# A change to a kernel

A Trainium2 kernel in raw Bass. Each change is traced through the code before it is run; then its result is given, and at the end why.

## The inputs

From the reference program:

~~~python
D_MODEL = 2048
BATCH = 1
SEQ = 256
DEPTH = 1
MEM_LEN = 256
HEAD_DIM = 128
DIFF_HEADS = 8
DIFF_HALF = HEAD_DIM // 2
DIFF_WIDTH = DIFF_HEADS * HEAD_DIM
MOBA_HEADS = 8
MOBA_WIDTH = MOBA_HEADS * HEAD_DIM
D_MIX = DIFF_WIDTH + MOBA_WIDTH
IN_COLS = 3 * DIFF_WIDTH + 3 * MOBA_WIDTH + D_MIX
MOBA_BLOCK = 256
MOBA_TOPK = 3
MOBA_Q_CHUNK = 32
DENSE_Q_BLOCK = 128
MEM_HEADS = 4
MEM_WIDTH = MEM_HEADS * HEAD_DIM
EPS = 1e-6
SPLITS = [DIFF_WIDTH, 2 * DIFF_WIDTH, 3 * DIFF_WIDTH,
          3 * DIFF_WIDTH + MOBA_WIDTH, 3 * DIFF_WIDTH + 2 * MOBA_WIDTH,
          3 * DIFF_WIDTH + 3 * MOBA_WIDTH]
kernel_name = "hybrid_diffattn_moba_gated_memxattn"
_drawn_inputs = setup_inputs
def setup_inputs(seed: int = 0) -> dict:
    key = jax.random.key(seed)
    ks = jax.random.split(key, 16)
    f32 = jnp.float32
    def w(k, shape, fan_in):
        return jax.random.normal(k, shape, f32) * fan_in ** -0.5
    def gain(k, shape):
        return 1.0 + 0.02 * jax.random.normal(k, shape, f32)
    return {
        "x": jax.random.normal(ks[0], (BATCH, SEQ, D_MODEL), f32),
        "mem": jax.random.normal(ks[1], (BATCH, MEM_LEN, D_MODEL), f32),
        "norm_mix_g": gain(ks[2], (DEPTH, D_MODEL)),
        "w_in": w(ks[3], (DEPTH, D_MODEL, IN_COLS), D_MODEL),
        "lambda_q1": 0.1 * jax.random.normal(ks[4], (DEPTH, DIFF_HALF), f32),
        "lambda_k1": 0.1 * jax.random.normal(ks[5], (DEPTH, DIFF_HALF), f32),
        "lambda_q2": 0.1 * jax.random.normal(ks[6], (DEPTH, DIFF_HALF), f32),
        "lambda_k2": 0.1 * jax.random.normal(ks[7], (DEPTH, DIFF_HALF), f32),
        "subln_g": gain(ks[8], (DEPTH, HEAD_DIM)),
        "w_out": w(ks[9], (DEPTH, D_MIX, D_MODEL), D_MIX),
        "norm_mem_g": gain(ks[10], (DEPTH, D_MODEL)),
        "mem_norm_g": gain(ks[11], (DEPTH, D_MODEL)),
        "w_q_mem": w(ks[12], (DEPTH, D_MODEL, MEM_WIDTH), D_MODEL),
        "w_kv_mem": w(ks[13], (DEPTH, D_MODEL, 2 * MEM_WIDTH), D_MODEL),
        "w_o_mem": w(ks[14], (DEPTH, MEM_WIDTH, D_MODEL), MEM_WIDTH),
        "final_g": gain(ks[15], (D_MODEL,)),
    }
def setup_inputs(seed=0):
    import zlib
    import numpy as np
    out = dict(_drawn_inputs(seed))
    spreads = {}
    factors = {'norm_mix_g': 4.109,
     'lambda_k1': 5.593,
     'lambda_q2': 5.852,
     'subln_g': 8.0,
     'norm_mem_g': 8.0,
     'mem_norm_g': 8.0,
     'final_g': 2.744}
    for name, (base, spread) in spreads.items():
        noise = np.random.default_rng([zlib.crc32(name.encode()), seed]).standard_normal(out[name].shape)
        drawn = base * np.exp(spread * noise) if base else spread * noise
        out[name] = __import__('jax').numpy.asarray(drawn.astype(out[name].dtype))
    for name, factor in factors.items():
        out[name] = (out[name] * factor).astype(out[name].dtype)
    return out
~~~

## The kernel

This version passes the check below. Parts that the changes do not touch are left out, as marked.

~~~python
from contextlib import ExitStack
import concourse.bass as bass
from concourse import mybir
F32 = mybir.dt.float32
F32R = mybir.dt.float32r
I32 = mybir.dt.int32
U16 = mybir.dt.uint16
ACT = mybir.ActivationFunctionType
ALU = mybir.AluOpType
AX = mybir.AxisListType
P = 128
SEQ = 256
DM = 2048
NT = SEQ // P
KO = DM // P
COLS = 512
GK = 4
NG = KO // GK
# ... lines 19 to 21 left out
HALF_D = P // 2
PAIR_HALVES = 4 * NG
SPLITS = 4
# ... lines 25 to 32 left out
class Kind:
    def __init__(self, name, maps, scale, first_pair):
        self.name, self.maps, self.scale, self.first_pair = name, maps, scale, first_pair
        self.diff = maps == 2
# ... lines 37 to 58 stand in the diff
WARM_UP = (5, 4, 2)
QK_TURN_AT = 1
Y_TURN_AT = 6
# ... lines 62 to 69 left out
def done_at(what, n, g):
    return TAIL_HALF0 + 2 * (TAIL.index((what, n, g)) + 1)
# ... lines 72 to 75 left out
def program(nc, x, mem, norm_mix_g, w_in, lambda_q1, lambda_k1, lambda_q2, lambda_k2,
            subln_g, w_out, norm_mem_g, mem_norm_g, w_q_mem, w_kv_mem, w_o_mem, final_g, out):
    with ExitStack() as ctx:
        def sbuf(name, shape, dtype=F32):
            return ctx.enter_context(nc.sbuf_tensor(name, shape, dtype))
        def sem(name):
            return ctx.enter_context(nc.semaphore(name))
# ... lines 83 to 86 left out
        aT_hi, aT_lo = aT[:, :, 0, :], aT[:, :, 1, :]
        yT_hi = sbuf("yT_hi", [P, KO, SEQ], F32R)
        yT_lo = sbuf("yT_lo", [P, KO, SEQ], F32R)
        cT_hi = sbuf("cT_hi", [P, GK, SEQ], F32R)
        cT_lo = sbuf("cT_lo", [P, GK, SEQ], F32R)
        xs = sbuf("xs", [P, NT, DM])
        mems = sbuf("mems", [P, NT, DM])
        qT_hi = sbuf("qT_hi", [P, 2, SEQ], F32R)
        qT_lo = sbuf("qT_lo", [P, 2, SEQ], F32R)
        kT_parts = sbuf("kT_parts", [P, 2, 2, SEQ], F32R)
# ... lines 97 to 101 left out
        ident = sbuf("ident", [P, P])
# ... lines 103 to 111 left out
        def carve(tensor, start, *shape):
            size = 1
            for s in shape:
                size *= s
            flat = tensor[:, start:start + size]
            if len(shape) == 1:
                return flat, start + size
            names = "abcd"[:len(shape)]
            view = flat.rearrange(f"p ({' '.join(names)}) -> p {' '.join(names)}",
                                  **{n: s for n, s in zip(names, shape)})
            return view, start + size
        qkT_sb, at = carve(pool, 0, 4, SEQ)
        gate_sb, at = carve(pool, at, NT, 2 * P)
        sig_sb, at = carve(pool, at, NT, 2 * P)
        prob_sb, at = carve(pool, at, 2, 2, SEQ + P)
        y_sb, at = carve(pool, at, NT, 2 * P)
        junk, at = carve(pool, at, COLS)
        assert at <= 9 * COLS
        r_rows = y_sb[:, :, 0:P]
        junk_row, _ = carve(pool, 0, DM)
        lam_in, _ = carve(pool, DM, 4, HALF_D)
        lam_prod, _ = carve(pool, DM + 4 * HALF_D, 2, HALF_D)
        qm_sb, at = carve(pool, 0, NT, COLS)
        km_sb, at = carve(pool, at, NT, COLS)
        vm_sb = km_sb
        qmT_sb, at = carve(pool, at, 4, SEQ)
# ... lines 138 to 143 stand in the diff
        prob_planes, at = carve(mem_flat, 0, 2, SEQ + P)
        prob_planes = prob_planes.bitcast(U16)
        probT_planes, at = carve(mem_flat, at, 2, SEQ + P)
        probT_planes = probT_planes.bitcast(U16)
        qk_planes, at = carve(mem_flat, at, NT, COLS)
        qk_planes = qk_planes.bitcast(U16)
        qkT_planes, at = carve(mem_flat, at, NT, COLS)
        qkT_planes = qkT_planes.bitcast(U16)
        y_planes, at = carve(mem_flat, at, NT, 2 * P)
        y_planes = y_planes.bitcast(U16)
        assert at <= NT * DM
        block_planes, block_planesT = [], []
        for b in range(2):
            view, _ = carve(pool, b * 4 * COLS, NT, COLS)
            block_planes.append(view)
            view, _ = carve(pool, (b * 4 + 2) * COLS, NT, COLS)
            block_planesT.append(view)
        yT_planes = sig_sb.bitcast(U16)
        yT_sb = y_sb.rearrange("p t c -> p (t c)").rearrange("p (u s) -> p u s", s=SEQ)
        def columns(start, *shape):
            return carve(small, start, *shape)
# ... lines 165 to 192 left out
        r_mem, at = columns(at, NT)
# ... lines 194 to 206 left out
        ps = ctx.enter_context(nc.psum_tensor("ps", [P, 8, COLS], F32))
# ... lines 208 to 219 left out
        half_done = sem("half_done")
# ... lines 221 to 226 left out
        block_lo = sem("block_lo")
        turn_planes = sem("turn_planes")
        turn_landed = [[sem(f"turn_landed{b}{t}") for t in range(NT)] for b in range(2)]
# ... lines 230 to 235 stand in the diff
        r_q_ready = sem("r_q_ready")
        r_x_ready = sem("r_x_ready")
        lam_steps = sem("lam_steps")
# ... lines 239 to 275 left out
        x1_ready = sem("x1_ready")
        x1_summed = sem("x1_summed")
        r_x1_steps = sem("r_x1_steps")
        q_scale_ready = sem("q_scale_ready")
        qm_ready = sem("qm_ready")
# ... lines 281 to 287 stand in the diff
        max_m_ready = sem("max_m_ready")
        exp_m_ready = sem("exp_m_ready")
        inv_m_ready = sem("inv_m_ready")
# ... lines 291 to 305 left out
        in_slabs = w_in[0].rearrange("(h k p) (s c) -> h p k s c", k=GK // 2, p=P, c=HEADS * P)
        tail_groups = {"out": w_out[0].rearrange(rows, k=GK // 2, p=P),
                       "qm": w_q_mem[0].rearrange(rows, k=GK // 2, p=P),
                       "km": w_kv_mem[0].rearrange(rows, k=GK // 2, p=P),
                       "vm": w_kv_mem[0].rearrange(rows, k=GK // 2, p=P),
                       "wo": w_o_mem[0].rearrange(rows, k=GK // 2, p=P)}
# ... lines 312 to 324 stand in the diff
        block = ctx.enter_context(nc.Block())
        @block.sync
        def _(sp):
            SLABS = {("diff", 0): (0, 1), ("diff", 1): (2, 6), ("moba", 0): (3, 4), ("moba", 1): (5, 7)}
            def load_pair_half(kind, pair, local, n):
                wait(sp, lo_made, PAIR_HALVES * pair + n - RAW + 1)
                for part, slab in enumerate(SLABS[kind.name, n // (2 * NG)]):
                    sp.dma_start(w_raw[:, n % RAW, :, part * 2 * P:(part + 1) * 2 * P],
                                 in_slabs[n % (2 * NG)][:, :, slab, bass.ds(2 * P * local, 2 * P)]
                                 ).then_inc(half_loaded[n % RAW], 16)
            def load_x(n):
                a, b = X_PARTS[n]
                sp.dma_start(xs[:, :, a:b], x_tiles[:, :, a:b]).then_inc(x_loaded[n], 16)
            def turn_probabilities(a, u):
                sp.wait_ge(planes_ready, 2 * a + u + 1)
                sp.nop(nofuse=True)
                sp.dma_start_transpose(probT_planes[:, u].rearrange("p (i q) -> p i q", q=P), prob_planes[:, u]
                                       ).then_inc(planes_turned[u], 16)
            def turn_qk(a, t):
                sp.wait_ge(qk_planes_ready, 2 * a + t + 1)
                sp.nop(nofuse=True)
                sp.dma_start_transpose(qkT_planes[:, t].rearrange("p (i q) -> p i q", q=P), qk_planes[:, t]
                                       ).then_inc(qk_turned[t], 16)
            def turn_y(a):
                sp.wait_ge(y_planes_ready, a + 1)
# ... lines 350 to 361 left out
            for n in range(PAIR_HALVES):
# ... lines 363 to 365 left out
                if n == 5:
# ... lines 367 to 369 left out
                    sp.dma_start(gains[2 * KO:2 * KO + 1, :], subln_g).then_inc(gains_loaded, 16)
                if n == 6:
                    for i, vec in enumerate((lambda_q1, lambda_k1, lambda_q2, lambda_k2)):
                        sp.dma_start(lam_in[:, i], vec[0].partition_broadcast(P)).then_inc(lam_loaded, 16)
# ... lines 374 to 376 left out
            with sp.Fori(2, KIND_PAIRS) as j:
# ... lines 378 to 380 left out
            with sp.Fori(KIND_PAIRS, PAIRS) as j:
# ... lines 382 to 384 left out
            for i, (what, n, g, hf) in enumerate(STREAM):
                first_col = n * COLS + (COLS if what == "vm" else 0)
                sp.wait_ge(lo_made, TAIL_HALF0 + i - RAW + 1)
                for k in range(GK // 2):
                    sp.dma_start(w_raw[:, i % RAW, k], tail_groups[what][2 * g + hf][:, k, first_col:first_col + COLS]
# ... lines 390 to 392 left out
                for b in range(len(TURNS)):
                    for t in range(NT):
                        if i == TURN_SPLIT[b][t] + 9:
                            sp.wait_ge(turn_planes, NT * b + t + 1)
                            sp.dma_start_transpose(block_planesT[b % 2][:, t].bitcast(U16)
# ... lines 398 to 403 stand in the diff
            sp.wait_ge(lo_made, TAIL_HALF0 + WO_HALF0 + 2)
            sp.dma_start(final_gs, final_g.partition_broadcast(P)).then_inc(final_g_loaded, 16)
            sp.wait_ge(out_ready[0], 1)
            sp.dma_start(out_tiles[:, 0, :], result[:, 0, :]).then_inc(out_stored, 16)
            for i, (q, engine) in enumerate(((0, 0), (2, 1), (1, 0), (3, 1))):
                sp.wait_ge(out_ready[engine], (2, 1, 3, 2)[i])
                cols = slice(q * COLS, (q + 1) * COLS)
                sp.dma_start(out_tiles[:, 1, cols], result[:, 1, cols]).then_inc(out_stored, 16)
            sp.wait_ge(out_stored, 16 * 5)
        CONSTS = 2 + 2 * HEADS
        @block.gpsimd
        def _(pool_e):
            pool_e.memset(ident[:, :], 0.0).then_inc(ident_ready, 1)
# ... lines 417 to 420 left out
            pool_e.affine_select(out=ident[:, :], in_=ident[:, :], compare_op=ALU.not_equal, fill=1.0,
# ... lines 422 to 430 left out
        def _(pe):
            def half_group(half, slot, banks, hi, lo, k0, first, last):
# ... lines 433 to 447 left out
                m.then_inc(half_done, 1)
# ... lines 449 to 451 left out
            def transpose_block(b):
                source, n, bank = BLOCKS[b]
                rows_of = {"x": xs, "mem": mems, "x1": xs}[source]
                before = [c for c in range(b) if BLOCKS[c][2] == bank]
                if source == "x" and n > 0:
                    pe.wait_ge(x_loaded[n + 1], 16)
                if source == "mem":
                    pe.wait_ge(mem_loaded, 16)
                if source == "x1":
                    pe.wait_ge(x1_ready, NT * (n + 1))
                if before:
                    pe.wait_ge(block_lo, 2 * (before[-1] + 1))
                for i in range(2):
                    if source == "x" and n == 0:
                        pe.wait_ge(x_loaded[i], 16)
                    for k in range(2):
                        for t in range(NT):
                            col = n * COLS + (2 * i + k) * P
                            m = pe.transpose(ps[:, bank + i, (k * NT + t) * P:(k * NT + t + 1) * P],
                                             rows_of[:, t, col:col + P], ident[:, :])
                    m.then_inc(block_made, 1)
                    if source == "x" and n == 0:
                        keep_busy(WARM_UP[1 + i])
# ... lines 475 to 493 left out
            def attend_values(n, a, slots):
# ... lines 495 to 503 left out
                if n == slots.yT_made:
                    pe.wait_ge(y_ready, a + 1)
                    for u in range(2):
                        for t in range(NT):
                            m = pe.transpose(ps[:, 6, (u * NT + t) * P:(u * NT + t + 1) * P],
                                             y_sb[:, t, u * P:(u + 1) * P], ident[:, :])
                    m.then_inc(yT_made, 1)
            def pair_window(j, kind, first=False):
                for n in range(PAIR_HALVES):
# ... lines 513 to 515 left out
                    if n == PAIR_HALVES // 2:
                        if first:
                            pe.wait_ge(gainsT_ready, 3)
                        wait(pe, v_ready, 2 * j)
                    if first and n < PAIR_HALVES // 2:
                        pe.wait_ge(block_lo, n + 1)
                    half_group(PAIR_HALVES * j + n, n % SPLITS, (0, 1) if n < PAIR_HALVES // 2 else (2, 3),
                               aT_hi, aT_lo, within * (GK // 2), within == 0, within == 2 * NG - 1)
                    if first:
                        if n in (0, 2, 4):
                            transpose_block(1 + n // 2)
                        if n == 5:
# ... lines 528 to 534 stand in the diff
                            m.then_inc(r_row_made, 1)
                    else:
                        attend_values(n, j - 1, WINDOW)
# ... lines 538 to 541 left out
            pe.transpose(ps[:, 3, 0:KO], mix_gain[:, :], ident[0:KO, 0:KO]).then_inc(gainsT_made, 1)
            transpose_block(0)
            pair_window(0, DIFF, True)
            with pe.Fori(1, KIND_PAIRS) as j:
                pair_window(j, DIFF)
# ... lines 547 to 555 stand in the diff
                    pe.wait_ge(yT_ready, PAIRS - 1)
                if (what, n, g) == ("out", 1, 0):
                    pe.wait_ge(v_ready, 2 * PAIRS)
                if (what, n, g) == ("out", 2, 0):
# ... lines 560 to 603 stand in the diff
                    for t in range(NT):
                        for h in range(4):
                            m = pe.matmul(ps[:, (4, 0)[t] + h // 2, (h % 2) * SEQ:(h % 2 + 1) * SEQ],
                                          qmT_sb[:, h, t * P:(t + 1) * P], kmT_sb[:, h, :], start=True, stop=True)
                        m.then_inc(scores_m_made, 1)
                if what == "vm" and g >= 2:
                    t = g - 2
                    pe.wait_ge(pm_ready, t + 1)
                    for kb in range(2):
                        for h in range(4):
                            m = pe.transpose(ps[:, (6, 4)[t] + kb, h * P:(h + 1) * P],
                                             pm_sb[:, t, h, kb * P:(kb + 1) * P], ident[:, :])
# ... lines 616 to 625 left out
            def project_output(t, piece):
# ... lines 627 to 630 left out
                if t == 1 and bank in before:
                    pe.wait_ge(x2_ready, before.index(bank) + 1)
# ... lines 633 to 640 left out
                for h in range(4):
                    if t == 0 and h % 2 == 0:
                        pe.wait_ge(lo_made, TAIL_HALF0 + WO_HALF0 + 2 * piece + h // 2 + 1)
                    hi, lo = split_rows(h)
# ... lines 645 to 659 left out
        def _(act):
            def split_hi(half, i, turn, tail=False):
                act.wait_ge(half_loaded[i % RAW], 32 * (turn + i // RAW + 1))
                raw = w_raw[:, i % RAW]
                if tail and i in range(WO_HALF0, WO_HALF0 + SPLITS):
                    act.activation(wo_hi[:, i - WO_HALF0], raw, ACT.Copy).then_inc(hi_made, 1)
                    return
                behind = 2 * SPLITS if tail and i >= WO_HALF0 else SPLITS
                wait(act, half_done, half - behind + 1)
                if isinstance(half, int) and half == 0:
                    act.activation(w_hi[:, 0, 0], raw[:, 0], ACT.Copy).then_inc(first_hi, 1)
                    act.activation(w_hi[:, 0, 1], raw[:, 1], ACT.Copy).then_inc(hi_made, 1)
                    return
                act.activation(w_hi[:, i % SPLITS], raw, ACT.Copy).then_inc(hi_made, 1)
            def block_hi_bank(b, i):
                source, n, bank = BLOCKS[b]
                first_gain = {"x": 0, "x1": KO, "mem": 2 * KO}[source]
                act.wait_ge(block_made, 2 * b + i + 1)
                for k in (2 * i, 2 * i + 1):
                    into = cT_hi[:, k] if source == "x1" else aT_hi[:, GK * n + k]
                    gain = first_gain + GK * n + k
                    m = act.activation(into, ps[:, bank + i, (k % 2) * SEQ:(k % 2 + 1) * SEQ], ACT.Identity,
                                       scale=gainsT[:, gain:gain + 1])
                m.then_inc(block_hi, 1)
            def split_turn(b, t):
                source, n = TURNS[b]
                cols = slice(n * COLS, (n + 1) * COLS)
                if source == "mem":
# ... lines 688 to 692 left out
                else:
                    act.wait_ge(x1_ready, NT * n + t + 1)
                if b >= 2:
# ... lines 696 to 702 stand in the diff
                               ).then_inc(turn_planes, 1)
# ... lines 704 to 711 stand in the diff
                    if k % 2:
                        m.then_inc(turn_hi, 1)
            def chunk_b_out(a, t):
                gate = ps[:, 2 + t, 2 * P:4 * P]
                act.activation(sig_sb[:, t], gate, ACT.Exp, scale=neg_r_x[:, t:t + 1])
                act.activation(gate_sb[:, t], gate, ACT.Identity, scale=r_x[:, t:t + 1]).then_inc(gate_ready, 1)
                act.activation(v_sb[:, t], ps[:, 2 + t, 0:2 * P], ACT.Identity, scale=r_x[:, t:t + 1]
                               ).then_inc(v_ready, 1)
            def merge_probabilities(a):
                for u in range(2):
                    act.wait_ge(planes_turned[u], 16 * a + 16)
                    act.nop(nofuse=True)
                    act.activation(probT[:, u].rearrange("p i q -> p (i q)").bitcast(U16)
                                   .rearrange("p (c h) -> p h c", h=2),
                                   probT_planes[:, u].rearrange("p (h c) -> p h c", h=2), ACT.Copy
                                   ).then_inc(probT_ready, 1)
            def merge_qk(a, t):
                act.wait_ge(qk_turned[t], 16 * a + 16)
                act.nop(nofuse=True)
                act.activation(qkT_sb[:, :, t * P:(t + 1) * P].bitcast(U16)
                               .rearrange("p i (q h) -> p h i q", h=2),
                               qkT_planes[:, t].rearrange("p (h i q) -> p h i q", h=2, q=P), ACT.Copy
# ... lines 734 to 749 left out
            def attend_scores(n, a, kind):
                if n == 8:
                    act.wait_ge(half_done, PAIR_HALVES * a + PAIR_HALVES // 2)
# ... lines 753 to 760 left out
                if n == 12:
                    act.wait_ge(qk_merged, 2 * a + 2)
                    act.activation(qT_hi[:, :, :], qkT_sb[:, 0:2], ACT.Copy).then_inc(qkT_hi_ready, 1)
                    act.wait_ge(k_scaled, a + 1)
                    act.activation(kT_parts[:, :, 0, :], qkT_sb[:, 2:4], ACT.Copy).then_inc(qkT_hi_ready, 1)
# ... lines 766 to 775 left out
            def attend_values(n, a, kind, slots):
# ... lines 777 to 787 left out
                if n in (2, 3):
                    if n == 2:
                        act.wait_ge(half_done, PAIR_HALVES * (a + 1))
# ... lines 791 to 832 left out
            block_hi_bank(1, 1)
            for n in range(PAIR_HALVES):
                if n in (3, 4, 5, 6):
                    block_hi_bank((n + 1) // 2, (n + 1) % 2)
# ... lines 837 to 849 left out
            act.wait_ge(r_x_ready, 1)
            with act.Fori(1, KIND_PAIRS) as j:
                pair_window(j, DIFF, DIFF)
# ... lines 853 to 899 stand in the diff
                    for h in range(4):
                        m = act.activation(pm_sb[:, t, h], ps[:, (4, 0)[t] + h // 2, (h % 2) * SEQ:(h % 2 + 1) * SEQ],
                                           ACT.Exp, bias=neg_max_m[:, t, h:h + 1], accum_out=sum_m[:, t, h:h + 1])
# ... lines 903 to 905 left out
            for t in range(NT):
                if t == 1:
                    split_hi(TAIL_HALF0 + WO_HALF0 + SPLITS, WO_HALF0 + SPLITS, 2 * PAIRS, True)
                    act.wait_ge(half_done, done_at("vm", 0, 3))
                    act.activation(vm_sb[:, 1], ps[:, 3, :], ACT.Identity, scale=r_mem[:, 1:2]).then_inc(vm_ready, 1)
                act.wait_ge(pmT_made, 2 * t + 1)
                act.activation(pmT_sb[:, t, 0].rearrange("p h q -> p (h q)"), ps[:, (6, 4)[t], :], ACT.Copy
                               ).then_inc(pmT_ready[0], 1)
            split_hi(TAIL_HALF0 + WO_HALF0 + SPLITS + 1, WO_HALF0 + SPLITS + 1, 2 * PAIRS, True)
            for t in range(NT):
                act.wait_ge(omT_made, t + 1)
                act.activation(cT_hi[:, :, t * P:(t + 1) * P],
                               ps[:, t, :].rearrange("p (h q) -> p h q", q=P), ACT.Copy
# ... lines 919 to 931 left out
            for q in (2, 3):
                cols = slice(q * COLS, (q + 1) * COLS)
                act.activation(result[:, 1, cols], result[:, 1, cols], ACT.Identity,
                               scale=r_x2[:, 1:2]).then_inc(out_ready[1], 1)
        @block.vector
        def _(dve):
            def split_lo(half, i, tail=False):
                over_yT = tail and i in range(WO_HALF0, WO_HALF0 + SPLITS)
                hi = wo_hi[:, i - WO_HALF0] if over_yT else w_hi[:, i % SPLITS]
                lo = wo_lo[:, i - WO_HALF0] if over_yT else w_lo[:, i % SPLITS]
                if isinstance(half, int) and half == 0:
# ... lines 943 to 946 left out
                    dve.tensor_tensor(lo[:, 1], w_raw[:, 0, 1], hi[:, 1].bitcast(F32), ALU.subtract
# ... lines 948 to 950 left out
                dve.tensor_tensor(lo, w_raw[:, i % RAW], hi.bitcast(F32), ALU.subtract).then_inc(lo_made, 1)
            def block_lo_bank(b, i):
                source, n, bank = BLOCKS[b]
                first_gain = {"x": 0, "x1": KO, "mem": 2 * KO}[source]
                dve.wait_ge(block_hi, 2 * b + i + 1)
                for k in (2 * i, 2 * i + 1):
                    hi, lo = (cT_hi[:, k], cT_lo[:, k]) if source == "x1" else \
                             (aT_hi[:, GK * n + k], aT_lo[:, GK * n + k])
                    gain = first_gain + GK * n + k
                    m = dve.scalar_tensor_tensor(lo, ps[:, bank + i, (k % 2) * SEQ:(k % 2 + 1) * SEQ],
                                                 gainsT[:, gain:gain + 1], hi.bitcast(F32),
                                                 ALU.mult, ALU.subtract)
                m.then_inc(block_lo, 1)
            def merge_turn(b):
                for t in range(NT):
                    dve.wait_ge(turn_landed[b % 2][t], 16 * (b // 2 + 1))
                    dve.tensor_copy(merged_rows(b)[:, t].bitcast(U16).rearrange("p (k q h) -> p h k q", q=P, h=2),
# ... lines 968 to 974 stand in the diff
                        dve.wait_ge(turn_hi, first + k // 2 + 1)
                    m = dve.scalar_tensor_tensor(lo, rows_k, gain, hi.bitcast(F32), ALU.mult, ALU.subtract)
                    if k % 2:
                        m.then_inc(turn_lo, 1)
            def rsqrt(y, a, scratch, steps, done):
                dve.tensor_scalar(y.bitcast(I32), a.bitcast(I32), -0.5, RSQRT_SEED, ALU.mult, ALU.add
                                  ).then_inc(steps, 1)
                for i in range(3):
                    dve.wait_ge(steps, done + 3 * i + 1)
                    dve.scalar_tensor_tensor(scratch, a, -0.5, y, ALU.mult, ALU.mult).then_inc(steps, 1)
                    dve.wait_ge(steps, done + 3 * i + 2)
                    dve.tensor_tensor(scratch, scratch, y, ALU.mult).then_inc(steps, 1)
                    dve.wait_ge(steps, done + 3 * i + 3)
                    dve.scalar_tensor_tensor(y, scratch, 1.5, y, ALU.add, ALU.mult).then_inc(steps, 1)
                dve.wait_ge(steps, done + RSQRT_STEPS)
            def silu_piece(a, i):
# ... lines 991 to 997 left out
                dve.tensor_tensor(gate, gate, s, ALU.mult).then_inc(silu_steps, 1)
            def attend_scores(n, a, kind):
# ... lines 1000 to 1010 left out
                if n in (14, 15):
# ... lines 1012 to 1017 left out
                    for t, cols, d in ((0, slice(SEQ, SEQ + P), slice(P, SEQ)), (1, slice(0, SEQ), slice(0, SEQ))):
                        bias = alibi[:, u, d].unsqueeze(1).to_broadcast([P, kind.maps, cols.stop - cols.start])
                        dve.scalar_tensor_tensor(prob_sb[:, u, 0:kind.maps, cols], banks[:, :, cols], r[:, t:t + 1],
                                                 bias, ALU.mult, ALU.add).then_inc(logits_ready, 1)
                    dve.wait_ge(logits_ready, 6 * a + 3 * u + 1)
                    dve.scalar_tensor_tensor(tile0, banks[:, :, SEQ + P:2 * SEQ], r[:, 0:1], tile0,
                                             ALU.mult, ALU.add).then_inc(logits_ready, 1)
# ... lines 1025 to 1029 left out
            def attend_values(n, a, kind, slots):
                local = a - kind.first_pair
                if n in (0, 1) and kind.diff:
# ... lines 1033 to 1036 left out
                    dve.scalar_tensor_tensor(mix[:, u], inv_sum1[:, u], neg_lam[:, 0:1], exp_sum[:, 0, u],
                                             ALU.mult, ALU.mult).then_inc(mix_steps, 1)
# ... lines 1039 to 1046 left out
                if n == slots.chain:
                    steps = y_steps[kind.name]
                    if kind.diff:
# ... lines 1050 to 1053 left out
                        dve.tensor_tensor(inv_sq, inv_sum0, inv_sum0, ALU.mult).then_inc(steps, 1)
# ... lines 1055 to 1062 left out
                        dve.tensor_tensor(y_scale, r_o, inv_sum0, ALU.mult).then_inc(steps, 1)
# ... lines 1064 to 1077 left out
                if n == slots.yT:
                    gain = sub_gain[:, 0:1] if kind.diff else 1.0
                    yT = yT_sb if slots.yT_made is None else ps[:, 6, :].rearrange("p (u s) -> p u s", s=SEQ)
                    hi = yT_hi[:, bass.ds(2 * a, 2), :]
                    lo = yT_lo[:, bass.ds(2 * a, 2), :]
# ... lines 1083 to 1090 left out
            def row_rms(sums, ms, r, steps, extra):
                dve.tensor_scalar(ms, sums, 1.0 / DM, EPS, ALU.mult, ALU.add).then_inc(steps, 1)
# ... lines 1093 to 1099 left out
            block_lo_bank(0, 1)
            split_lo(1, 1)
            block_lo_bank(1, 0)
            split_lo(2, 2)
            block_lo_bank(1, 1)
            for n in range(PAIR_HALVES):
                if n in (3, 4, 5, 6):
                    block_lo_bank((n + 1) // 2, (n + 1) % 2)
                if n > 0:
                    split_lo(n + 2, n + 2)
                if n == 6:
# ... lines 1111 to 1113 left out
                    dve.tensor_scalar(sub_gain, gainsT[:, 3 * KO:3 * KO + 1], 1.0 - LAM_INIT, None, ALU.mult
                                      ).then_inc(gainsT_ready, 1)
                if n == 6:
                    dve.wait_ge(x_summed, NT)
                    row_rms(x_sq, x_ms, r_x, r_x_steps, 0)
                    dve.tensor_copy(r_rows, r_x.unsqueeze(2).to_broadcast([P, NT, P])).then_inc(r_rows_ready, 1)
# ... lines 1120 to 1126 stand in the diff
                if n == 9:
                    dve.wait_ge(lam_loaded, 64)
                    for i in range(2):
                        dve.tensor_tensor(lam_prod[:, i], lam_in[:, 2 * i], lam_in[:, 2 * i + 1], ALU.mult
# ... lines 1131 to 1142 left out
                attend_scores(n, 0, DIFF)
            with dve.Fori(1, KIND_PAIRS) as j:
                pair_window(j, DIFF, DIFF)
# ... lines 1146 to 1167 stand in the diff
                        dve.tensor_tensor(xs[:, t, cols], xs[:, t, cols], ps[:, 2 * (n % 2) + t, :], ALU.add
                                          ).then_inc(x1_ready, 1)
                if i == 36:
                    dve.wait_ge(mem_summed, 8)
# ... lines 1172 to 1196 stand in the diff
                    dve.reciprocal(inv_sum_m[:, t], sum_m[:, t]).then_inc(inv_m_ready, 1)
                    dve.wait_ge(inv_m_ready, t + 1)
                    dve.tensor_tensor(pm_sb[:, t], pm_sb[:, t], inv_sum_m[:, t].unsqueeze(2).to_broadcast([P, 4, SEQ]),
                                      ALU.mult).then_inc(pm_ready, 1)
# ... lines 1201 to 1208 left out
            for t in range(NT):
                if t == 1:
                    dve.wait_ge(half_done, done_at("vm", 0, 3))
                    dve.tensor_scalar(vm_sb[:, 0], ps[:, 2, :], r_mem[:, 0:1], None, ALU.mult).then_inc(vm_ready, 1)
# ... lines 1213 to 1216 left out
            for t in range(NT):
                dve.wait_ge(omT_hi_ready, t + 1)
                tok = slice(t * P, (t + 1) * P)
                dve.tensor_tensor(cT_lo[:, :, tok], ps[:, t, :].rearrange("p (h q) -> p h q", q=P),
                                  cT_hi[:, :, tok].bitcast(F32), ALU.subtract).then_inc(omT_ready, 1)
# ... lines 1222 to 1228 left out
            for t in range(NT):
# ... lines 1230 to 1256 left out
                for i in range(3):
                    dve.wait_ge(r_x2_steps, 9 * t + 4 + 2 * i)
                    dve.scalar_tensor_tensor(s, half, y, y, ALU.mult, ALU.mult).then_inc(r_x2_steps, 1)
# ... lines 1260 to 1283 left out
~~~

## The check

Each version is built for the chip and then run in the instruction-level simulator with its race detector on. The run must end, and the outputs must be finite and agree with the reference within bounds. A version can fail by a data race, a semaphore race, a deadlock, NaN or inf, wrong values, a read of memory that it has not written, or a refusal by the build. The simulator fills memory that was never written with NaN and refuses most reads of bytes that still belong to an earlier tile.

## Change 1, to the kernel above

~~~diff
--- before.py
+++ after.py
@@ -37,22 +37,20 @@
 DIFF = Kind("diff", 2, DIFF_SCALE, 0)
 MOBA = Kind("moba", 1, HEAD_SCALE, KIND_PAIRS)
 TAIL = ([("out", 0, g) for g in range(3)] + [("out", 1, g) for g in range(3)]
-        + [("out", 0, 3), ("out", 1, 3), ("out", 2, 0), ("out", 2, 1), ("out", 2, 2), ("qm", 0, 0),
-           ("out", 2, 3), ("qm", 0, 1), ("out", 3, 0), ("out", 3, 1), ("out", 3, 2), ("qm", 0, 2),
-           ("out", 3, 3), ("km", 0, 0), ("km", 0, 1), ("qm", 0, 3), ("km", 0, 2), ("km", 0, 3)]
+        + [("out", 0, 3), ("out", 1, 3)] + [("out", 2, g) for g in range(4)] + [("km", 0, g) for g in range(3)]
+        + [("out", 3, g) for g in range(4)] + [("km", 0, 3)] + [("qm", 0, g) for g in range(4)]
         + [("vm", 0, g) for g in range(4)])
 WO_HALF0 = 2 * len(TAIL)
 TAIL_GROUP0 = PAIRS * 2 * NG
 TAIL_HALF0 = 2 * TAIL_GROUP0
 STREAM = [(what, n, g, hf) for what, n, g in TAIL for hf in range(2)] + [
     ("wo", n, 0, hf) for n in range(4) for hf in range(2)]
-BLOCKS = (("x", 0, 4), ("x", 1, 6), ("x", 2, 4), ("x", 3, 6), ("x1", 3, 4))
-BLOCK_AFTER = {19: 4}
-TURNS = (("mem", 0), ("x1", 0), ("x1", 1), ("mem", 1), ("mem", 2), ("x1", 2), ("mem", 3))
-TURN_SPLIT = ((12, 13), (15, 16), (18, 19), (21, 22), (26, 27), (28, 28), (33, 34))
-TURN_MERGE = (15, 19, 22, 24, 29, 31, 36)
-TURN_OUT = (17, 20, 25, 29, 35, 32, 38)
-OUT_ORDER = (0, 1, 2, 3, 5, 4, 6)
+BLOCKS = (("x", 0, 4), ("x", 1, 6), ("x", 2, 4), ("x", 3, 6))
+TURNS = (("mem", 0), ("mem", 1), ("mem", 2), ("mem", 3), ("x1", 0), ("x1", 1), ("x1", 2), ("x1", 3))
+TURN_SPLIT = ((12, 13), (14, 15), (16, 17), (20, 21), (23, 24), (27, 28), (33, 34), (39, 39))
+TURN_MERGE = (15, 18, 20, 26, 27, 31, 36, 42)
+TURN_OUT = (19, 22, 25, 29, 30, 32, 40, 43)
+KM_TURN = (44, 45)
 WO_PIECES = (((0, 512, 2), (512, 512, 3), (1024, 512, 4), (1536, 512, 5)),
              ((0, 512, 0), (512, 512, 1), (1024, 512, 6), (1536, 256, 7), (1792, 256, 2)))
 X_PARTS = ((0, 256), (256, 512), (512, 1024), (1024, 1536), (1536, 2048))
@@ -138,6 +136,8 @@
         kmT_sb, at = carve(pool, at, 4, SEQ)
         assert at <= 8 * COLS
         mem_flat = mems[:, :, :].rearrange("p t d -> p (t d)")
+        km_planes, _ = carve(pool, 0, NT, COLS)
+        km_planesT, _ = carve(pool, 4 * COLS, NT, COLS)
         pm_sb, at = carve(mem_flat, 0, NT, 4, SEQ)
         pmT_sb, at = carve(mem_flat, at, NT, 2, 4, P)
         result = mems
@@ -230,6 +230,8 @@
         turn_merged = sem("turn_merged")
         turn_hi = sem("turn_hi")
         turn_lo = sem("turn_lo")
+        km_planes_ready = sem("km_planes_ready")
+        km_turned = [sem("km_turned0"), sem("km_turned1")]
         x_summed = sem("x_summed")
         x_ms_ready = sem("x_ms_ready")
         r_x_steps = sem("r_x_steps")
@@ -281,7 +283,6 @@
         qmT_made = sem("qmT_made")
         qmT_ready = sem("qmT_ready")
         km_ready = sem("km_ready")
-        kmT_made = sem("kmT_made")
         kmT_ready = sem("kmT_ready")
         vm_ready = sem("vm_ready")
         scores_m_made = sem("scores_m_made")
@@ -312,13 +313,24 @@
         x_tiles = x[0].rearrange("(t p) d -> p t d", p=P)
         mem_tiles = mem[0].rearrange("(t p) d -> p t d", p=P)
         out_tiles = out[0].rearrange("(t p) d -> p t d", p=P)
+        kT_rows = kT_parts[:, :, :, :].rearrange("p u r s -> p (u r) s")
+        def qm_rows(g, hf):
+            if g == 1:
+                return kT_rows[:, 2 * hf:2 * hf + 2], (qT_hi, qT_lo)[hf], 0
+            if g == 0:
+                return cT_hi, cT_lo, 2 * hf
+            return yT_hi, yT_lo, (g - 2) * GK + 2 * hf
         def merged_rows(b):
             source, n = TURNS[b]
             return mems[:, :, n * COLS:(n + 1) * COLS] if source == "mem" else block_planes[b % 2]
         def turn_operands(b, k):
             source, n = TURNS[b]
             rows_k = merged_rows(b)[:, :, k * P:(k + 1) * P]
-            hi, lo = (cT_hi[:, k], cT_lo[:, k]) if source == "x1" else (aT_hi[:, GK * n + k], aT_lo[:, GK * n + k])
+            if source == "x1":
+                his, los, at_k = qm_rows(n, k // 2)
+                hi, lo = his[:, at_k + k % 2], los[:, at_k + k % 2]
+            else:
+                hi, lo = aT_hi[:, GK * n + k], aT_lo[:, GK * n + k]
             gain = {"x1": KO, "mem": 2 * KO}[source] + GK * n + k
             by_tile = "p (t q) -> p t q"
             return rows_k, hi.rearrange(by_tile, q=P), lo.rearrange(by_tile, q=P), gainsT[:, gain:gain + 1]
@@ -398,6 +410,11 @@
                                                    .rearrange("p (i q) -> p i q", q=P),
                                                    block_planes[b % 2][:, t].bitcast(U16)
                                                    ).then_inc(turn_landed[b % 2][t], 16)
+                for t in range(NT):
+                    if i == KM_TURN[t] + 9:
+                        sp.wait_ge(km_planes_ready, t + 1)
+                        sp.dma_start_transpose(km_planesT[:, t].bitcast(U16).rearrange("p (i q) -> p i q", q=P),
+                                               km_planes[:, t].bitcast(U16)).then_inc(km_turned[t], 16)
                 if i == MEM_LOAD_AT:
                     sp.wait_ge(probT_ready, 2 * PAIRS)
                     sp.dma_start(mems[:, :, :], mem_tiles).then_inc(mem_loaded, 16)
@@ -528,7 +545,7 @@
                             pe.wait_ge(gains_loaded, 48)
                             pe.transpose(ps[:, 2, 0:2 * KO + 1], gains[:, :], ident[0:2 * KO + 1, 0:2 * KO + 1]
                                          ).then_inc(gainsT_made, 1)
-                        if n == 7:
+                        if n == 9:
                             pe.wait_ge(r_rows_ready, 1)
                             for t in range(NT):
                                 m = pe.transpose(ps[:, 6, t * P:(t + 1) * P], r_rows[:, t], ident[:, :])
@@ -547,9 +564,8 @@
             with pe.Fori(KIND_PAIRS, PAIRS) as j:
                 pair_window(j, MOBA)
             banks_of = {("out", 0): (0, 1), ("out", 1): (2, 3), ("out", 2): (0, 1), ("out", 3): (2, 3),
-                        ("qm", 0): (6, 7), ("km", 0): (0, 1), ("vm", 0): (2, 3)}
-            operand = {"out": (yT_hi, yT_lo), "qm": (cT_hi, cT_lo), "km": (aT_hi, aT_lo),
-                       "vm": (aT_hi, aT_lo)}
+                        ("qm", 0): (6, 7), ("km", 0): (4, 5), ("vm", 0): (2, 3)}
+            operand = {"out": (yT_hi, yT_lo), "km": (aT_hi, aT_lo), "vm": (aT_hi, aT_lo)}
             for w, (what, n, g) in enumerate(TAIL):
                 if (what, n, g) == ("out", 0, 0):
                     pe.wait_ge(qk_planes_ready, 2 * PAIRS)
@@ -560,44 +576,33 @@
                     pe.wait_ge(x1_ready, NT * 1)
                 if (what, n, g) == ("out", 3, 0):
                     pe.wait_ge(x1_ready, NT * 2)
-                if what == "km" and g == 0:
-                    pe.wait_ge(x1_ready, NT * 3)
                 if what == "km":
-                    pe.wait_ge(turn_lo, 2 * (OUT_ORDER.index(TURNS.index(("mem", g))) + 1))
+                    pe.wait_ge(turn_lo, 2 * (TURNS.index(("mem", g)) + 1))
                 if what == "vm" and g == 0:
                     pe.wait_ge(x1_ready, NT * 4)
                 if what == "qm":
-                    if ("x1", g) in TURNS:
-                        pe.wait_ge(turn_lo, 2 * (OUT_ORDER.index(TURNS.index(("x1", g))) + 1))
-                    else:
-                        pe.wait_ge(block_lo, 2 * (BLOCKS.index(("x1", g, 4)) + 1))
-                hi, lo = operand[what]
+                    pe.wait_ge(turn_lo, 2 * (TURNS.index(("x1", g)) + 1))
                 for hf in range(2):
                     if (what, n, g, hf) == ("out", 0, 3, 1):
                         pe.wait_ge(yT_ready, PAIRS)
-                    k0 = (g * GK if what in ("out", "km", "vm") else 0) + hf * (GK // 2)
+                    if what == "qm":
+                        hi, lo, k0 = qm_rows(g, hf)
+                    else:
+                        hi, lo = operand[what]
+                        k0 = g * GK + hf * (GK // 2)
                     half_group(TAIL_HALF0 + 2 * w + hf, (2 * w + hf) % SPLITS, banks_of[what, n], hi, lo, k0,
                                g == 0 and hf == 0, g == NG - 1 and hf == 1)
                     if 2 * w + hf <= 9:
                         attend_values(2 * w + hf, PAIRS - 1, LAST)
-                if w in BLOCK_AFTER:
-                    transpose_block(BLOCK_AFTER[w])
-                if (what, n, g) == ("km", 0, 2):
+                if (what, n, g) == ("vm", 0, 0):
                     pe.wait_ge(qm_ready, NT)
+                    pe.wait_ge(km_ready, NT)
                     for h in range(4):
                         for t in range(NT):
                             m = pe.transpose(ps[:, 4 + h // 2, ((h % 2) * NT + t) * P:((h % 2) * NT + t + 1) * P],
                                              qm_sb[:, t, h * P:(h + 1) * P], ident[:, :])
                         if h % 2:
                             m.then_inc(qmT_made, 1)
-                if (what, n, g) == ("vm", 0, 0):
-                    pe.wait_ge(km_ready, NT)
-                    for h in range(4):
-                        for t in range(NT):
-                            m = pe.transpose(ps[:, 6 + h // 2, ((h % 2) * NT + t) * P:((h % 2) * NT + t + 1) * P],
-                                             km_sb[:, t, h * P:(h + 1) * P], ident[:, :])
-                        if h % 2:
-                            m.then_inc(kmT_made, 1)
                 if (what, n, g) == ("vm", 0, 1):
                     pe.wait_ge(qmT_ready, 2)
                     pe.wait_ge(kmT_ready, 2)
@@ -696,7 +701,7 @@
                     if TURNS[b - 2][0] == "mem":
                         act.wait_ge(turn_merged, NT * (b - 1))
                     else:
-                        act.wait_ge(turn_lo, 2 * (OUT_ORDER.index(b - 2) + 1))
+                        act.wait_ge(turn_lo, 2 * (b - 1))
                 rows_of = {"mem": mems, "x1": xs}[source]
                 act.activation(block_planes[b % 2][:, t].bitcast(U16).rearrange("p (h c) -> p h c", h=2),
                                rows_of[:, t, cols].bitcast(U16).rearrange("p (c h) -> p h c", h=2), ACT.Copy
@@ -704,8 +709,8 @@
             def turn_out_hi(b):
                 source, n = TURNS[b]
                 act.wait_ge(turn_merged, NT * (b + 1))
-                if source == "x1" and n > 0:
-                    act.wait_ge(half_done, done_at("qm", 0, n - 1))
+                if source == "x1" and n >= 2:
+                    act.wait_ge(half_done, done_at("out", 3, 3))
                 for k in range(GK):
                     rows_k, hi, _, gain = turn_operands(b, k)
                     m = act.activation(hi, rows_k, ACT.Identity, scale=gain)
@@ -853,47 +858,46 @@
             pair_window(KIND_PAIRS, DIFF, MOBA)
             with act.Fori(KIND_PAIRS + 1, PAIRS) as j:
                 pair_window(j, MOBA, MOBA)
-            block_half = {2 * w + 2: b for w, b in BLOCK_AFTER.items()}
             for i in range(2 * len(TAIL)):
                 split_hi(TAIL_HALF0 + i + 2, i + 2, 2 * PAIRS, True)
                 if i <= LAST.yT:
                     attend_values(i, PAIRS - 1, MOBA, LAST)
-                if i in block_half:
-                    block_hi_bank(block_half[i], 0)
-                if i - 1 in block_half:
-                    block_hi_bank(block_half[i - 1], 1)
                 for b in range(len(TURNS)):
                     for t in range(NT):
                         if i == TURN_SPLIT[b][t]:
                             split_turn(b, t)
                     if i == TURN_OUT[b]:
                         turn_out_hi(b)
-                if i in (23, 24, 30, 39):
-                    n = {23: 0, 24: 1, 30: 2, 39: 3}[i]
+                if i in KM_TURN:
+                    t = i - KM_TURN[0]
+                    act.wait_ge(km_ready, NT)
+                    act.wait_ge(turn_lo, 2 * len(TURNS))
+                    act.activation(km_planes[:, t].bitcast(U16).rearrange("p (h c) -> p h c", h=2),
+                                   km_sb[:, t].bitcast(U16).rearrange("p (c h) -> p h c", h=2), ACT.Copy
+                                   ).then_inc(km_planes_ready, 1)
+                if i in (31, 35, 36, 41):
+                    n = {31: 0, 35: 1, 36: 2, 41: 3}[i]
                     act.wait_ge(x1_ready, NT * (n + 1))
                     for t in range(NT):
                         m = act.activation(junk[:, :], xs[:, t, n * COLS:(n + 1) * COLS], ACT.Square,
                                            accum_out=x1_sq[:, t, n:n + 1])
                         m.then_inc(x1_summed, 1)
                         act.wait_ge(x1_summed, NT * n + t + 1)
-                if i == 44:
+                if i == 48:
                     act.wait_ge(half_done, done_at("qm", 0, 3))
                     act.wait_ge(q_scale_ready, 1)
+                    act.wait_ge(km_turned[1], 16)
                     act.activation(qm_sb[:, 1], ps[:, 7, :], ACT.Identity, scale=q_scale[:, 1:2]
                                    ).then_inc(qm_ready, 1)
-                if i == 46:
+                if i == 50:
                     act.wait_ge(qmT_made, 1)
                     act.activation(qmT_sb[:, 0:2].rearrange("p h s -> p (h s)"), ps[:, 4, :], ACT.Copy
                                    ).then_inc(qmT_ready, 1)
-                if i == 48:
+                if i == 41:
                     act.wait_ge(half_done, done_at("km", 0, 3))
                     act.wait_ge(r_mem_steps, 2 + RSQRT_STEPS)
-                    act.activation(km_sb[:, 1], ps[:, 1, :], ACT.Identity, scale=r_mem[:, 1:2]
+                    act.activation(km_sb[:, 1], ps[:, 5, :], ACT.Identity, scale=r_mem[:, 1:2]
                                    ).then_inc(km_ready, 1)
-                if i == 50:
-                    act.wait_ge(kmT_made, 1)
-                    act.activation(kmT_sb[:, 0:2].rearrange("p h s -> p (h s)"), ps[:, 6, :], ACT.Copy
-                                   ).then_inc(kmT_ready, 1)
                 if i in (53, 54):
                     t = i - 53
                     act.wait_ge(max_m_ready, t + 1)
@@ -968,7 +972,7 @@
                                     block_planesT[b % 2][:, t].bitcast(U16)
                                     .rearrange("p (h k q) -> p h k q", h=2, q=P)).then_inc(turn_merged, 1)
             def turn_out_lo(b):
-                first = 2 * OUT_ORDER.index(b)
+                first = 2 * b
                 for k in range(GK):
                     rows_k, hi, lo, gain = turn_operands(b, k)
                     if k % 2 == 0:
@@ -1120,7 +1124,7 @@
                     for kind in (DIFF, MOBA):
                         dve.tensor_scalar(r_q[kind.name], r_x, kind.scale, None, ALU.mult).then_inc(r_q_ready, 1)
                     dve.tensor_scalar(neg_r_x, r_x, -1.0, None, ALU.mult).then_inc(r_x_ready, 1)
-                if n == 8:
+                if n == 10:
                     dve.wait_ge(r_row_made, 1)
                     dve.tensor_copy(r_row[:, :], ps[:, 6, 0:SEQ]).then_inc(r_row_ready, 1)
                     dve.wait_ge(r_row_ready, 1)
@@ -1146,22 +1150,17 @@
             pair_window(KIND_PAIRS, DIFF, MOBA)
             with dve.Fori(KIND_PAIRS + 1, PAIRS) as j:
                 pair_window(j, MOBA, MOBA)
-            block_half = {2 * w + 2: b for w, b in BLOCK_AFTER.items()}
             for i in range(2 * len(TAIL)):
                 split_lo(TAIL_HALF0 + i + 2, i + 2, True)
                 if i <= LAST.yT:
                     attend_values(i, PAIRS - 1, MOBA, LAST)
-                if i in block_half:
-                    block_lo_bank(block_half[i], 0)
-                if i - 1 in block_half:
-                    block_lo_bank(block_half[i - 1], 1)
                 for b in range(len(TURNS)):
                     if i == TURN_MERGE[b]:
                         merge_turn(b)
                     if i == TURN_OUT[b]:
                         turn_out_lo(b)
-                if i in (14, 16, 26, 38):
-                    n = {14: 0, 16: 1, 26: 2, 38: 3}[i]
+                if i in (14, 16, 24, 38):
+                    n = {14: 0, 16: 1, 24: 2, 38: 3}[i]
                     dve.wait_ge(half_done, done_at("out", n, 3))
                     for t in range(NT):
                         cols = slice(n * COLS, (n + 1) * COLS)
@@ -1172,25 +1171,29 @@
                     dve.tensor_reduce(mem_sq, mem_sq4, axis=AX.X, op=ALU.add).then_inc(r_mem_steps, 1)
                     dve.wait_ge(r_mem_steps, 1)
                     row_rms(mem_sq, mem_ms, r_mem, r_mem_steps, 1)
-                if i == 42:
+                if i == 44:
                     dve.wait_ge(x1_summed, 4 * NT)
                     dve.tensor_reduce(x1_tot, x1_sq, axis=AX.X, op=ALU.add).then_inc(r_x1_steps, 1)
                     dve.wait_ge(r_x1_steps, 1)
                     row_rms(x1_tot, x1_ms, r_x1, r_x1_steps, 1)
                     dve.tensor_scalar(q_scale, r_x1, HEAD_SCALE, None, ALU.mult).then_inc(q_scale_ready, 1)
                     dve.wait_ge(q_scale_ready, 1)
-                if i == 44:
+                if i == 48:
                     dve.wait_ge(half_done, done_at("qm", 0, 3))
                     dve.tensor_scalar(qm_sb[:, 0], ps[:, 6, :], q_scale[:, 0:1], None, ALU.mult).then_inc(qm_ready, 1)
-                if i == 46:
+                if i == 50:
                     dve.wait_ge(qmT_made, 2)
                     dve.tensor_copy(qmT_sb[:, 2:4].rearrange("p h s -> p (h s)"), ps[:, 5, :]).then_inc(qmT_ready, 1)
-                if i == 48:
+                if i == 41:
                     dve.wait_ge(half_done, done_at("km", 0, 3))
-                    dve.tensor_scalar(km_sb[:, 0], ps[:, 0, :], r_mem[:, 0:1], None, ALU.mult).then_inc(km_ready, 1)
-                if i == 50:
-                    dve.wait_ge(kmT_made, 2)
-                    dve.tensor_copy(kmT_sb[:, 2:4].rearrange("p h s -> p (h s)"), ps[:, 7, :]).then_inc(kmT_ready, 1)
+                    dve.tensor_scalar(km_sb[:, 0], ps[:, 4, :], r_mem[:, 0:1], None, ALU.mult).then_inc(km_ready, 1)
+                if i == 47:
+                    for t in range(NT):
+                        dve.wait_ge(km_turned[t], 16)
+                        dve.tensor_copy(kmT_sb[:, :, t * P:(t + 1) * P].bitcast(U16)
+                                        .rearrange("p i (q h) -> p h i q", h=2),
+                                        km_planesT[:, t].bitcast(U16).rearrange("p (h i q) -> p h i q", h=2, q=P)
+                                        ).then_inc(kmT_ready, 1)
                 if i in (54, 55):
                     t = i - 54
                     dve.wait_ge(exp_m_ready, t + 1)
~~~

### Trace

1. Hunks, in order.
 - Constants: new TAIL, BLOCKS down to four, eight TURNS, KM_TURN; OUT_ORDER gone.
 - `km_planes` at pool[0:1024], `km_planesT` at pool[2048:3072].
 - Semaphores: `km_planes_ready`, two `km_turned`; `kmT_made` removed.
 - `qm_rows` puts qm operands in cT (g0), kT_parts/qT (g1), yT (g2, g3).
 - SP: two km transposes at stream positions 53, 54.
 - PE: r_row transpose n 7 to 9; km in banks 4, 5; x1 block and km transposes removed; qm transposes moved after vm g0.
 - ACT: turn waits renumbered, squares and km/qm steps moved, km split added.
 - DVE: r_row copy n 8 to 10, x1 group 2 at i = 24, kmT merge at i = 47, other steps moved.

2. TAIL positions: out0/out1 at 0–7, out2 8–11, km g0–2 12–14, out3 15–18, km g3 19, qm 20–23, vm 24–27. The total is still 28, so WO_HALF0 stays 56. `split_hi` at iteration i handles half i+2 and waits for half i-2. A wait in iteration i on half i+2 or earlier is therefore reachable, provided PE's other waits are.

3. DVE x1 waits: i = 14 needs half 13, 16 needs 15, 24 needs 23, 38 needs 37. All are reachable. PE's out2 at half 16 waits x1_ready 2 (i = 14); out3 at half 30 waits 4 (i = 16); vm at half 48 waits 8 (i = 38).

4. turn_lo is emitted in b order, TURN_OUT = 19, 22, 25, 29, 30, 32, 40, 43. `first = 2 * b` fits. PE km g0 at half 24 needs 2 (i = 19), g1 needs 4 (22), g2 at half 28 needs 6 (25), g3 at 38 needs 8 (29). qm at 40, 42, 44, 46 needs 10, 12, 14, 16 (30, 32, 40, 43). Each increment comes at an iteration before the half it gates, so no cycle forms here.

5. Does a plane buffer get rewritten early? `split_turn(b)` waits on b-2. For b = 2 to 5 the earlier turn is mem, and turn_merged NT*(b-1) covers it. For b = 6, `turn_lo >= 10` means turn 4 is out; for b = 7, 12 means turn 5. ACT at 33 and 39 meets DVE work from 30 and 32. turn_landed cannot be filled by a later DMA, because SP waits turn_planes, which follows that merge.

6. Can SP hold up a merge? SP at stream s needs lo half s-RAW. Turn 0's second transpose is at 22 with its merge at DVE i = 15, when half 17 is made: RAW ≥ 5. That same pair passed before. Turn 6 (43, merge 36) and km (54, merge 47) give the same bound; turn 7 (48, merge 42) is looser. The other turns are no tighter.

7. Turn 1 moves from splits at 15, 16 to 14, 15, as mem rather than x1. Its planes lie at pool[2048:3072], prob_sb; its transposed planes at [3072:4096], which contains `y_sb` [3584:4096], aliased by `yT_sb`. Is the last yT read over? ACT at 14 has only half 12, whereas yT_ready gates half 13, so the ACT wait alone does not prove it. SP issues at 23 after lo half 23-RAW, and DVE runs attend_values only for `i <= LAST.yT`. RAW and LAST are left out; with RAW at 8, half 15 is made at DVE i = 13, behind any read at 12 or earlier. No printed line shows a fault.

8. qm operands. kT_rows has four rows: hf 0 takes rows 0–1 with qT_hi as lo, hf 1 rows 2–3 with qT_lo. `turn_operands` writes `his[:, at_k + k % 2]` with hf = k // 2, the same places PE reads. The attention's PE reads precede the tail halves ACT waits for; matmuls complete in program order per the Trainium skill's TensorE page. DVE's lo writes follow turn_hi. For g2, g3, yT rows 0–7 are rewritten after `done_at("out", 3, 3)`, half 37, before turns 6 and 7 at 40, 43. All are F32R with 256 columns.

9. `over_yT` suggests wo_hi shares yT, and its split has no half_done wait. It starts at i = 54; ACT at 53 has already waited for half 51, past qm's last half 47. cT is rewritten after omT_made, later on PE.

10. km chain. PE writes banks 4, 5 from half 24. The old schedule used bank 4 for the x1 block, now removed. Attention reads there belong to `LAST`, partly unseen; half 24's lo follows DVE iteration 22 in queue order, and ACT's hi likewise. ACT and DVE at 41 wait half 39 and write km_sb [1024:2048], formerly transposed planes 0. Turn 6 merged there at DVE 36, and ACT's turn_out_hi(6) at 40 waited turn_merged 14.

11. ACT at 44, 45 writes km_planes over block_planes[0], and SP's destination is block_planes[1]. Both hold merged rows of turns 6 and 7. `act.wait_ge(turn_lo, 2 * len(TURNS))` is 16: both turns read. km_ready 2 makes km_sb complete. SP waits km_planes_ready before reading.

12. DVE at 47 waits both km_turned, reads km_planesT and writes kmT_sb [3072:4096], whose old turn 7 contents DVE merged at 42. The view (h, i, q) = 2×4×128 equals 1024 halfwords, landing at kmT[:, head, token]. This is SBUF U16 copying, legal for DVE.

13. qm_sb over km_planes: ACT half 1 waits km_turned[1]; DVE half 0 at 48 follows its own waits at 47. qmT over km_planesT: ACT at 50 waits qmT_made, which follows qm_ready 2, including DVE's 48 after the merge. vm_sb over km_sb: DVE's overwrite follows km_turned, which follows ACT's split.

14. PE after half 49 waits qm_ready and km_ready, so banks 4, 5 and 6, 7 are read out before qmT transposes or pm transposes. Scores after half 51 wait qmT_ready 2 and kmT_ready 2 (DVE 47, 50; ACT 50); half 51 needs only DVE i = 49. Removed kmT_made had no other printed user.

15. Statistics: ACT squares at 31, 35, 36, 41 follow x1_ready from 14, 16, 24, 38; DVE 44 waits eight sums. junk at [4096:4608] avoids every plane. r_mem finishes at DVE 36 before 41.

16. r_row: PE n = 9 follows r_rows_ready at DVE n = 6, and bank 6 was emptied by block_lo 8 at n = 7. DVE copies at n = 10, before attend_scores(10). Could an earlier n read r_row? The reader is left out; ACT starts planes at n = 8 and takes k_scaled at 12, after qk_merged, which suggests a later read.

17. No printed line yields a fault. The riskiest new accesses are the km planes over both turn buffers, closed by the turn_lo 16 wait and the km_turned waits. Turn 1's earlier landing on y_sb and the r_row move rest partly on unseen lines. The forecast is a pass.

Verdict before the run: it passes the check (chance of passing: 75 in 100).

### Result

The version passed the check. It also gave the right result on a Trainium2 chip.

## Why change 1 passed

A near version failed with a data race:

~~~text
RaceCondition: Single-core race (core 0)
WRITE(pool) without proper synchronization with prior op READ(pool) that updates km_turned1 to 16, but this WRITE only waited on km_turned1 >= 0. The prior op is SDMA packets on HWDGE queue of SP (qSPDynamicHW) engines 0,1,2,3,4,5,6,7,8,9,10,11,12,13,14,15 (#435 on engine 0).
Prior Instruction I-861 :  SP DmaTransposeAnt wait:S[km_planes_ready]>=2 out=[dt.uint16@pool_set+5120:[[9216, 128], [128, 8], [1, 128]]] in=[dt.uint16@pool_set+1024:[[9216, 128], [1, 1024]]] tile_src_rows=16 tile_src_cols=128  update:S[km_turned1]+=16
[cut]
~~~

From that version to this one:

~~~diff
--- before.py
+++ after.py
@@ -546,5 +546,5 @@
                             pe.transpose(ps[:, 2, 0:2 * KO + 1], gains[:, :], ident[0:2 * KO + 1, 0:2 * KO + 1]
                                          ).then_inc(gainsT_made, 1)
-                        if n == 7:
+                        if n == 9:
                             pe.wait_ge(r_rows_ready, 1)
                             for t in range(NT):
@@ -887,4 +887,5 @@
                     act.wait_ge(half_done, done_at("qm", 0, 3))
                     act.wait_ge(q_scale_ready, 1)
+                    act.wait_ge(km_turned[1], 16)
                     act.activation(qm_sb[:, 1], ps[:, 7, :], ACT.Identity, scale=q_scale[:, 1:2]
                                    ).then_inc(qm_ready, 1)
@@ -1124,5 +1125,5 @@
                         dve.tensor_scalar(r_q[kind.name], r_x, kind.scale, None, ALU.mult).then_inc(r_q_ready, 1)
                     dve.tensor_scalar(neg_r_x, r_x, -1.0, None, ALU.mult).then_inc(r_x_ready, 1)
-                if n == 8:
+                if n == 10:
                     dve.wait_ge(r_row_made, 1)
                     dve.tensor_copy(r_row[:, :], ps[:, 6, 0:SEQ]).then_inc(r_row_ready, 1)
~~~

It could most easily have broken where `qm_sb` reuses the bytes of `km_planes`. Both are carved from `pool` at 0, so `qm_sb[:, 1]` and `km_planes[:, 1]` are both fp32 columns 512 to 1023. The SP queue's transpose reads those columns, and ACT writes them at `i == 48`.

ACT's two other waits there, `done_at("qm", 0, 3)` and `q_scale_ready`, say nothing of that DMA. PE meets `kmT_ready` only after half 51. The line that orders the pair is `act.wait_ge(km_turned[1], 16)`.

The near version lacks it. Its message names I-861, waiting on `km_planes_ready` >= 2, with input at `pool_set+1024` in uint16, which is fp32 column 512. It says the write had "only waited on km_turned1 >= 0". The writing instruction is cut off. It is likely this activation, since the missing wait stands directly before it.

The other half, `qm_sb[:, 0]`, is written by DVE at 48, after its own waits on both `km_turned` at 47.

The deciding rule is from the Trainium skill's DMA page: only the full 16 on the completion semaphore shows that the transfer is done. The message shows the checker demanding the same semaphore.

The trace in hindsight. The forecast was right. Step 13 decided it: it named "qm_sb over km_planes" and closed ACT's half by the `km_turned[1]` wait, which is the line that the near version lacks.

Step 10 is false in "half 24's lo follows DVE iteration 22": `split_lo(TAIL_HALF0 + i + 2, i + 2, True)` opens iteration 22, so that lo follows iteration 21. The same holds for "ACT's hi likewise".

Steps 7 and 16 rested on left-out lines, and step 7 also on a supposed RAW of 8; step 10 left part of `LAST` unseen. The pass shows that the checker found no fault in those places, and the chip gave the right result; it does not reveal RAW or the unseen lines.

To carry over. When a buffer is split into planes for a transposing DMA in bytes that a later result reuses, check that each engine writing that result waits, itself or through a signal that follows such a wait, for the full completion count of the DMA that reads them, half by half.
